# A change to a kernel

A Trainium2 kernel in raw Bass. Each change is traced through the code before it is run; then its result is given, and at the end why.

## The inputs

From the reference program:

~~~python
D_MODEL = 1024
BATCH = 1
SEQ = 256
DEPTH = 2
A_HEADS = 4
A_KEY_DIM = 128
A_VAL_DIM = 128
A_KEY_WIDTH = A_HEADS * A_KEY_DIM
A_WIDTH = A_HEADS * A_VAL_DIM
HGRN_CHUNK = 64
B_WIDTH = D_MODEL - A_WIDTH
B_BLOCKS = 8
B_BLOCK_DIM = B_WIDTH // B_BLOCKS
B_CONV = 4
RG_C = 8.0
C_HEADS = 16
C_HEAD_DIM = D_MODEL // C_HEADS
Q_BLOCK = 128
D_FF = 2816
FFN_CONV = 3
EPS = 1e-6
N_EVEN = (DEPTH + 1) // 2
N_ODD = DEPTH // 2
EVEN_SIZES = (A_KEY_WIDTH, A_KEY_WIDTH, A_WIDTH, A_WIDTH, B_WIDTH, B_WIDTH)
EVEN_IN = sum(EVEN_SIZES)
ODD_SIZES = (D_MODEL, D_MODEL, D_MODEL, C_HEADS)
ODD_IN = sum(ODD_SIZES)
N_MIXERS = 2
N_EVEN_2 = (DEPTH + 1) // 2
N_ODD_2 = DEPTH // 2
MLA_HEADS = 16
QK_NOPE = 64
QK_ROPE = 32
V_DIM = 64
Q_LORA = 384
KV_LORA = 256
MLA_IN = Q_LORA + KV_LORA + QK_ROPE
ROPE_THETA = 10000.0
NEG_INF = -1e30
S5_GROUP = 16
S5_GROUPS = D_MODEL // S5_GROUP
S5_STATE = 64
DT_MIN = 0.001
DT_MAX = 0.1
N_EXPERTS = 8
TOP_K = 2
D_FF_EXPERT = 3584
def setup_inputs(seed=0):
    out = dict(first_inputs(seed))
    for name, value in second_inputs(seed + 1).items():
        if name != "x":
            out[name + "_2"] = value
    return out
def setup_inputs(seed=0):
    import zlib
    import numpy as np
    out = dict(_drawn_inputs(seed))
    spreads = {}
    factors = {'hgrn_lb_logits': 4.924,
     'rg_ba': 8.0,
     'rg_bx': 8.0,
     'ffn_conv_b': 3.364,
     'mix_norm_2': 2.893,
     'mla_q_norm_2': 8.0,
     'mla_kv_norm_2': 5.224,
     's5_lambda_re_2': 64.0,
     's5_lambda_im_2': 26.824,
     's5_log_dt_2': 39.2,
     's5_b_re_2': 59.384,
     's5_b_im_2': 50.248,
     's5_c_re_2': 29.936,
     's5_c_im_2': 51.24,
     'ffn_norm_2': 3.825}
    for name, (base, spread) in spreads.items():
        noise = np.random.default_rng([zlib.crc32(name.encode()), seed]).standard_normal(out[name].shape)
        drawn = base * np.exp(spread * noise) if base else spread * noise
        out[name] = __import__('jax').numpy.asarray(drawn.astype(out[name].dtype))
    for name, factor in factors.items():
        out[name] = (out[name] * factor).astype(out[name].dtype)
    return out
~~~

## The kernel

This version passes the check below. Parts that the changes do not touch are left out, as marked.

~~~python
from contextlib import ExitStack
import numpy as np
import concourse.bass as bass
from concourse import mybir
P = 128
T = 256
D = 1024
KD = D // P
HEADS = 16
HD = D // HEADS
ROPE = 32
EPS = 1e-6
# ... lines 13 to 20 left out
EXPERTS = 8
FE = 3584
FE_TILES = FE // P
Q_LORA, KV_LORA = 384, 256
S5_TILES = 32
SLOTS = 4
SLOT = 6144
UNIT_TILES = 6
WORK = 4
HALF = SLOT // 2
HALVES = 7
SPREAD_AT, PLACE_AT, GATHER_AT = 2, 6, 10
CAP = 96
# ... lines 34 to 75 left out
FFN = {"ffn0": FF_TILES, "ffn1": FF_TILES, "ffn2": FF_TILES, "moe": EXPERTS * FE_TILES}
FT0, _t = {}, 0
for _name, _c in FFN.items():
    FT0[_name] = _t
# ... lines 80 to 122 left out
    def wait(self, n=None):
        self.eng.wait_ge(self.sem, self.n if n is None else n)
def build_program(nc, a):
    ctx = ExitStack()
    with ctx:
# ... lines 128 to 131 left out
        slots = [sb(f"slot{i}", [P, SLOT]) for i in range(SLOTS)]
# ... lines 133 to 145 left out
        wr = sb("wr", [P, KD, EXPERTS])
# ... lines 147 to 152 left out
        crowded = sb("crowded", [P, 1], mybir.dt.int32)
# ... lines 154 to 159 left out
        before = cst[:, CST["before"]:CST["before"] + P]
# ... lines 161 to 165 left out
        ps = ctx.enter_context(nc.psum_tensor("ps", [P, 8, 512], F32))
# ... lines 167 to 172 left out
        def y_sum(d):
            return ps[:, d // 5, d % 5 * CAP:d % 5 * CAP + CAP]
        def pair(f, k):
            return ps[:, 4 + f % 2 * 2 + k, 0:T]
# ... lines 177 to 187 left out
        sq_ready = sem("sq_ready")
        sum_ready = sem("sum_ready")
        rms_ready = sem("rms_ready")
        rstd_ready = sem("rstd_ready")
        tile_ready = sem("tile_ready")
        tile_taken = sem("tile_taken")
        up_ready = sem("up_ready")
        gate_init = sem("gate_init")
        gate_conv = sem("gate_conv")
        gate_act = sem("gate_act")
        val_init = sem("val_init")
        conv_step = sem("conv_step")
        hid_ready = sem("hid_ready")
        acc_ready = sem("acc_ready")
        mix_ready = sem("mix_ready")
        act_own, dve_own = sem("act_own"), sem("dve_own")
        hg = {n: sem("hg_" + n) for n in (
            "forget", "logf", "bcum", "decay", "exps", "gated", "vturned", "vtaken", "scores",
            "scopied", "masked", "kturned", "ktaken", "upd", "state", "out", "outtaken", "total",
            "root", "lbdiff", "lbexp")}
        rg = {n: sem("rg_" + n) for n in (
            "softplus", "rate", "conv", "product", "gates", "decay", "square", "root")}
        at = {n: sem("at_" + n) for n in (
            "flog", "fbias", "logsig", "c", "vtile", "vtaken", "scores", "max", "exp", "prob",
            "pturned", "eventaken", "oddtaken", "out", "posrow", "poscol", "reduced", "trig", "turned", "roped")}
        s5 = {n: sem("s5_" + n) for n in (
            "dt", "angle", "mag", "trig", "bbar", "bturned", "btaken", "steps", "turns", "phase", "sincos",
            "bu", "rotated", "turned", "sums", "state", "y", "ysum", "z")}
        rt = {n: sem("rt_" + n) for n in (
            "logits", "diff", "exp", "comb", "spread", "taken")}
        moe_loaded = [sem(f"moe_loaded{i}") for i in range(HALVES)]
        moe_free = sem("moe_free")
        mo = {n: sem("mo_" + n) for n in (
            "sel", "pos", "posm", "flag", "hturned", "htaken", "pick", "gathered", "xready", "place",
            "yetaken", "yturned", "yeready", "spread", "added", "weighted", "pturned")}
        out_turned, out_taken, out_stored = sem("out_turned"), sem("out_taken"), sem("out_stored")
        kh, lf, bc, eb, en, ed = (part(4 * i, 4) for i in range(6))
        qd, kd, ku, oo, rr = lf, en, ed, kh, bc
        st = part(24, 6)
        vt = vtok[0:CHUNK].rearrange("p a (b n) -> p (a b) n", n=P)
        kt = yT[0:CHUNK].rearrange("p a (b n) -> p (a b) n", n=P)
        sc = hT[0:CHUNK, 0:4].rearrange("p a n -> p (a n)")
        xc = part(30, 4).rearrange("p (a n) -> p a n", a=4)
        rm = part(34, 4).rearrange("p (a n) -> p a n", a=4)
        ra, gr_, gi_ = hT[:, 4:8], mixT[:, 4:8], sq[:, 4:8]
        gbuf, vbuf, hid = ([part(4 * k + i) for i in range(4)] for k in range(3))
        gnorm, vnorm = ([part(24 + 2 * k + i) for i in range(2)] for k in range(2))
        cum, fz, fa = (scr[0:HEADS, i * T:(i + 1) * T] for i in range(3))
        negc = scr[0:HEADS, 4 * T:4 * T + 3 * P]
        mraw = part(0, 6).rearrange("p (a n) -> p a n", a=6)
        mnorm = part(6, 5).rearrange("p (a n) -> p a n", a=5)
        qpe_raw = part(12, 4).rearrange("p (a n) -> p a n", a=4)
        kpe, cos, sin, ang, turns, red, mag_ = (part(16 + i) for i in range(7))
        posf = scr[0:1, 24 * T:25 * T]
        onesrow = scr[0:1, 25 * T:25 * T + P]
        tmp = part(30, 2).rearrange("p (a n) -> p a n", a=2)
        pbuf, pTs = ([scr[:, (at_ + 3 * i) * P:(at_ + 3 * i + 3) * P] for i in range(4)]
                     for at_ in (2 * 26, 2 * 32))
        fours = [part(4 * i, 4).rearrange("p (a n) -> p a n", a=4) for i in range(8)]
        sv = fours[0]
        ss, scs, sA, sB, sC, sD = zip(fours[1:7], (
            fours[7], proj[:, 16:20], mixT[:, 0:4], mixT[:, 4:8], proj[:, 8:12], proj[:, 12:16]))
        xg = [part(i, 3).rearrange("p (a n) -> p a n", a=KD) for i in (12, 29)]
        ye = part(18, 4)[0:CAP]
        pick = part(22)[:, 0:2 * CAP].rearrange("p (g n) -> p g n", g=2)
        weighted = part(17)[:, 0:2 * CAP].rearrange("p (g n) -> p g n", g=2)
        place = part(23)[0:CAP]
        ysum = part(26, 3).rearrange("p (a n) -> p a n", a=KD)
        posm = part(24)[:, 0:2 * 8].rearrange("p (g n) -> p g n", g=2)
        sel = part(25)[:, 0:2 * 8].rearrange("p (g n) -> p g n", g=2)
        s5p = part(34, 2).rearrange("p (a n) -> p a n", a=16)
        bexp = mixT[:].rearrange("p a n -> p (a n)").rearrange("p (r t c) -> p r t c", r=2, t=S5_TILES)
        bbar = proj[:, 8:16].rearrange("p a n -> p (a n)").rearrange("p (r t c) -> p r t c", r=2,
                                                                   t=S5_TILES)
        bT = vtok[:].rearrange("p r (q n) -> p r q n", n=P)
        cT = yT[:].rearrange("p a n -> p (a n)").rearrange("p (r q n) -> p r q n", r=2, q=KD)
        DT, LA, ANG, TRN, RED, MAG, SIN, ABS, COS, AR, AI, DEN, GR, GI, PHI, S1 = range(16)
        (LMAX, LD0, LD1, LD2, LSUM, LREC, LB, OML, SPA, SPE, SPL, SPM, SP4, SP8, LG0, LG1, MX0, MX1,
         IX0, IX1, CB0, CB1, GA, GB) = range(24)
        scale_of = {"fox": 1.0, "mla": float(np.float32((HD + ROPE) ** -0.5))}
# ... lines 268 to 273 stand in the diff
            sp.dma_start(proj[:, 0:8].rearrange("p a n -> p (a n)").rearrange(
                "p (g d) -> p g d", g=2), a["x"].rearrange("g p d -> p g d")).then_inc(x_loaded, 16)
            for dst, name in ((cst[:, :], "cst"), (vec[:, :], "vec"), (wf[:, :, :], "wf"),
                              (wr[:, :, :], "wr"), (rgw[:, :, :, :], "rgw"),
                              (pos_i[:, :], "positions")):
                sp.dma_start(dst, a[name]).then_inc(small_loaded, 16)
            for name in STREAM:
                sizes, u0, w = phase_units(name), UNIT0[name], a["w_" + name]
                def load(u, unit, name=name, sizes=sizes, w=w, u0=u0):
                    sp.wait_ge(slot_free, unit + u0 + 1)
                    sp.dma_start(slots[(u0 + u) % SLOTS][:, 0:sizes[u]],
                                 w[bass.ds(unit, 1), :, 0:sizes[u]].rearrange("o p n -> p (o n)")
                                 ).then_inc(slot_loaded[(u0 + u) % SLOTS], 16)
                fours = len(sizes) // SLOTS if name in FFN else 0
                if fours:
                    with sp.Fori(0, fours) as i:
                        for u in range(SLOTS):
                            load(u, i * SLOTS + u)
                for u in range(fours * SLOTS, len(sizes)):
                    load(u, u)
                if name == "ffn2":
                    sp.wait_ge(x_ready, 6 * KD)
# ... lines 296 to 312 stand in the diff
                    :, g * D:(g + 1) * D]).then_inc(out_stored, 16)
            sp.wait_ge(out_stored, 32)
        @block.gpsimd
        def _(pool):
            pool.memset(ones[:, :], 1.0).then_inc(cleared, 1)
            pool.memset(xbp[:, :, 0:3], 0.0).then_inc(cleared, 1)
            pool.wait_ge(hg["scopied"], 2)
            pool.affine_select(out=sc, in_=sc, pattern=[[0, 16], [1, CHUNK]], base=0,
                               channel_multiplier=-1, compare_op=ALU.is_ge, fill=0.0
                               ).then_inc(hg["masked"], 1)
            def phase(q):
                if q >= 2:
                    pool.wait_ge(s5["state"], q - 1)
                pool.wait_ge(s5["steps"], 4 * (q + 1))
                pool.tensor_scalar(ss[q % 2], sv, ROUND, -ROUND, ALU.add, ALU.add
                                   ).then_inc(s5["turns"], 1)
                pool.wait_ge(s5["turns"], q + 1)
                pool.tensor_tensor(sv, sv, ss[q % 2], ALU.subtract).then_inc(s5["phase"], 1)
            def difference(q):
                pool.wait_ge(s5["turned"], q + 1)
                pool.tensor_tensor(sC[q % 2], sC[q % 2], sD[q % 2], ALU.subtract
                                   ).then_inc(s5["sums"], 1)
            phase(0)
            for q in range(KD):
                difference(q)
                if q + 1 < KD:
                    phase(q + 1)
        @block.scalar
        def _(act):
            own = Order(act, act_own)
            def squares(name, src, ready, first, at_=0):
                for c in range(dict(NORMS)[name]):
                    act.wait_ge(ready, first + c + 1)
                    act.activation(sq[:, at_ + c], src[:, c], ACT.Square).then_inc(sq_ready, 1)
            def root(name):
                n = NORM_NO[name]
                act.wait_ge(sum_ready, n + 1)
                if n:
                    act.wait_ge(rstd_ready, n)
                act.activation(rms[:, :], sum_of(name), ACT.Sqrt, bias=EPS,
                               scale=1.0 / (P * dict(NORMS)[name])).then_inc(rms_ready, 1)
            def pre_norm(name):
                squares(name, xT, x_ready, (X_VERSION[name] - 1) * KD)
                root(name)
            def take(phase, i, dst, func=ACT.Copy, **kw):
                n = TILE0[phase] + i
                act.wait_ge(tile_ready, n + 1)
                src = ps[:, 2 + n % 2, 0:T] if phase == "s5_in" else work(n)
                act.activation(dst, src, func, **kw).then_inc(tile_taken, 1)
            def post_linear_norm(phase, name):
                for i in range(KD + 1):
                    if i < KD:
                        take(phase, i, yT[:, i])
                    if i:
                        act.wait_ge(tile_taken, TILE0[phase] + i)
                        act.activation(sq[:, i - 1], yT[:, i - 1], ACT.Square).then_inc(sq_ready, 1)
                root(name)
            def post_ffn_norm(no, name):
                for i in range(KD):
                    act.wait_ge(acc_ready, no * KD + i // 2 * 2 + 2)
                    act.activation(sq[:, i], acc(i), ACT.Square).then_inc(sq_ready, 1)
                root(name)
            def hgrn_rglru():
                for i in range(4):
                    take("even_in", i, proj[:, i], ACT.Silu)
                for i in range(4, 8):
                    take("even_in", i, proj[:, i], ACT.Sigmoid)
                for i in range(8, 12):
                    take("even_in", i, proj[:, i])
                for i in range(12, 16):
                    take("even_in", i, proj[:, i], ACT.Sigmoid)
                act.wait_ge(hg["forget"], 4)
                act.activation(lf, proj[:, 4:8].rearrange("p a n -> p (a n)"), ACT.Ln
                               ).then_inc(hg["logf"], 1)
                for i in range(16, 20):
                    take("even_in", i, xbp[:, i - 16, 3:3 + T])
                act.wait_ge(hg["bcum"], 4)
                act.activation(eb, bc, ACT.Exp).then_inc(hg["exps"], 1)
                act.activation(en, bc, ACT.Exp, scale=-1.0).then_inc(hg["exps"], 1)
                act.wait_ge(hg["decay"], 1)
# ... lines 393 to 476 left out
            def feed_forward(phase, conv):
                layer = {"ffn0": 0, "ffn1": 1}.get(phase, 0)
                def hidden(j, f, i):
                    n = f + FT0[phase]
                    if phase == "moe":
                        act.wait_ge(up_ready, 2 * n + 1)
                        act.activation(gbuf[j % 4], pair(j, 0), ACT.Silu).then_inc(gate_act, 1)
                        return
                    act.wait_ge(up_scaled, 2 * n + 1)
                    if not conv:
                        act.activation(gbuf[j % 4], gnorm[j % 2], ACT.Silu).then_inc(gate_act, 1)
                        return
                    bias = vec[:, bass.ds(VEC["ffn_conv_b"] + layer * 2 * FF_TILES + f, 1)]
                    tap = vec[:, bass.ds(VEC["ffn_conv_w"] + (layer * 3 + 2) * 2 * FF_TILES + f, 1)]
                    bias_v = vec[:, bass.ds(VEC["ffn_conv_b"] + (layer * 2 + 1) * FF_TILES + f, 1)]
                    tap_v = vec[:, bass.ds(
                        VEC["ffn_conv_w"] + ((layer * 3 + 2) * 2 + 1) * FF_TILES + f, 1)]
                    act.activation(gbuf[j % 4], gnorm[j % 2], ACT.Identity, bias=bias, scale=tap
                                   ).then_inc(gate_init, 1)
                    act.wait_ge(gate_conv, n + 1)
                    act.activation(gbuf[j % 4], gbuf[j % 4], ACT.Gelu_apprx_tanh
                                   ).then_inc(gate_act, 1)
                    act.wait_ge(up_scaled, 2 * n + 2)
                    act.activation(vbuf[j % 4], vnorm[j % 2], ACT.Identity, bias=bias_v,
                                   scale=tap_v).then_inc(val_init, 1)
                loops = (FFN[phase] - (4 if phase == "ffn2" else 0)) // 4
                with act.Fori(0, loops) as i:
                    for j in range(4):
                        hidden(j, i * 4 + j, i)
                for f in range(loops * 4, FFN[phase]):
                    hidden(f, f, 0)
                    if phase == "ffn2" and f in (FFN[phase] - 6, FFN[phase] - 5):
                        s5_parameters(f - (FFN[phase] - 6))
            def s5_parameters(k):
                if k == 0:
                    act.activation(s5p[:, DT], v("log_dt", 0, 32), ACT.Exp).then_inc(s5["dt"], 1)
                    return
                act.wait_ge(s5["angle"], 1)
                act.activation(s5p[:, MAG], s5p[:, LA], ACT.Exp).then_inc(s5["mag"], 1)
                act.activation(s5p[:, SIN], s5p[:, RED], ACT.Sin).then_inc(s5["trig"], 1)
                own.mark(act.activation(s5p[:, ABS], s5p[:, RED], ACT.Abs))
                own.wait()
                act.activation(s5p[:, COS], s5p[:, ABS], ACT.Sin, scale=-1.0,
                               bias=float(np.pi / 2)).then_inc(s5["trig"], 1)
            def mla():
                pre_norm("m0")
                for i in range(6):
                    take("mla_in", i, mraw[:, i])
                squares("mq", mraw, tile_taken, TILE0["mla_in"])
                squares("mkv", mraw[:, 3:5], tile_taken, TILE0["mla_in"] + 3, at_=3)
                root("mq")
                act.wait_ge(at["reduced"], 1)
                act.activation(sin, red, ACT.Sin).then_inc(at["trig"], 1)
                own.mark(act.activation(mag_, red, ACT.Abs))
                own.wait()
                act.activation(cos, mag_, ACT.Sin, scale=-1.0, bias=float(np.pi / 2)
                               ).then_inc(at["trig"], 1)
                root("mkv")
                for i in range(8):
                    take("mla_uq", i, proj[:, i])
                for i in range(8, 12):
                    take("mla_uq", i, qpe_raw[:, i - 8])
                for i in range(8):
                    take("mla_uk", i, proj[:, 8 + i])
                take_values(4)
                attention("mla")
                for i in range(KD):
                    take("mla_o", i, yT[:, i])
            def s5_mixer():
                pre_norm("m2")
                def steps(q):
                    if q:
                        act.wait_ge(s5["phase"], q)
                    for j in range(4):
                        act.activation(sv[:, j], time_row, ACT.Copy,
                                       scale=s5p[:, PHI, 4 * q + j:4 * q + j + 1]
                                       ).then_inc(s5["steps"], 1)
                def sincos(q):
                    act.wait_ge(s5["phase"], q + 1)
                    act.activation(ss[q % 2], sv, ACT.Sin, scale=TWO_PI_SAFE
                                   ).then_inc(s5["sincos"], 1)
                    own.mark(act.activation(scs[q % 2], sv, ACT.Abs))
                    own.wait()
                    act.activation(scs[q % 2], scs[q % 2], ACT.Sin, scale=-TWO_PI_SAFE,
                                   bias=float(np.pi / 2)).then_inc(s5["sincos"], 1)
                    act.wait_ge(s5["sincos"], 2 * q + 2)
                    if q + 1 < KD:
                        steps(q + 1)
                act.wait_ge(s5["angle"], 2)
                steps(0)
                for b in range(4):
                    act.wait_ge(s5["bturned"], b + 1)
                    act.activation(vtok[:, b // 2, (b % 2) * 512:(b % 2) * 512 + 512],
                                   ps[:, 4 + b, :], ACT.Copy).then_inc(s5["btaken"], 1)
                for q in range(KD):
                    take("s5_in", q, proj[:, q])
                    sincos(q)
                for q in range(KD):
                    act.wait_ge(s5["ysum"], q + 1)
                    act.activation(hT[:, q], sq[:, q], ACT.Gelu_apprx_tanh).then_inc(s5["z"], 1)
                for j in range(KD):
# ... lines 578 to 589 stand in the diff
                    for b in range(4):
                        act.wait_ge(rt["spread"], b + 1)
                        act.activation(mixT[:, 2 * b:2 * b + 2].rearrange("p a n -> p (a n)"),
                                       ps[:, b, :], ACT.Copy).then_inc(rt["taken"], 1)
                    feed_forward("moe", False)
                with act.Else():
                    experts_gathered()
            def router():
                pre_norm("m3")
                act.wait_ge(rt["diff"], 2)
                act.activation(tiny[:, GA:GA + 1, 0:2], tiny[:, GA:GA + 1, 0:2], ACT.Exp
                               ).then_inc(rt["exp"], 1)
                for b in range(4):
                    act.wait_ge(mo["hturned"], b + 1)
                    act.activation(vtok[:, b // 2, (b % 2) * 512:(b % 2) * 512 + 512],
                                   ps[:, 4 + b, :], ACT.Copy).then_inc(mo["htaken"], 1)
            act.wait_ge(small_loaded, 16 * 6)
            act.wait_ge(hg["lbdiff"], 3)
            act.activation(tiny[:, LD0:LD0 + 3, 0:4], tiny[:, LD0:LD0 + 3, 0:4], ACT.Exp
                           ).then_inc(hg["lbexp"], 1)
            own.mark(act.activation(tiny[:, SPA, 0:4], v("rg_lambda", 0, 4), ACT.Abs))
            own.wait()
            own.mark(act.activation(tiny[:, SPE, 0:4], tiny[:, SPA, 0:4], ACT.Exp, scale=-1.0))
            own.wait()
            act.activation(tiny[:, SPL, 0:4], tiny[:, SPE, 0:4], ACT.Ln, bias=1.0
                           ).then_inc(rg["softplus"], 1)
            pre_norm("n0")
            hgrn_rglru()
            post_linear_norm("even_out", "n1")
            pre_norm("n2")
            feed_forward("ffn0", True)
            post_ffn_norm(0, "n3")
            pre_norm("n4")
            fox()
            post_linear_norm("odd_out", "n5")
            pre_norm("n6")
            feed_forward("ffn1", True)
            post_ffn_norm(1, "n7")
            mla()
            pre_norm("m1")
            feed_forward("ffn2", False)
            s5_mixer()
            router()
            experts()
            pre_norm("mf")
            for b in range(4):
                act.wait_ge(out_turned, b + 1)
                act.activation(proj[:, 2 * b:2 * b + 2].rearrange("p a n -> p (a n)"), ps[:, b, :],
                               ACT.Copy).then_inc(out_taken, 1)
        @block.tensor
        def _(pe):
            def need(phase, u):
                n = UNIT0[phase] + u
                pe.wait_ge(slot_loaded[n % SLOTS], LOADED[n])
                return slots[n % SLOTS]
            def total(name, at_=0):
                tiles = dict(NORMS)[name]
                if NORM_NO[name]:
                    pe.wait_ge(rms_ready, NORM_NO[name])
                for c in range(tiles):
                    pe.wait_ge(sq_ready, SQ0[name] + max(c, 1) + 1)
                    m = pe.matmul(sum_of(name), ones[:, :], sq[:, at_ + c], start=c == 0,
                                  stop=c == tiles - 1, skip_group_check=True)
                m.then_inc(sum_ready, 1)
            def linear(phase, src, ready, first, some=None, ring=WORK, bank0=4):
                tiles, k = LINEAR[phase]
                per = UNIT_TILES if k == KD else tiles
                for i in some or range(tiles):
                    n = TILE0[phase] + i
                    if i % per == 0 or some:
                        w = need(phase, i // per)
                    if n >= ring:
                        pe.wait_ge(tile_taken, n - ring + 1)
                    for c in range(k):
                        if i == 0:
                            pe.wait_ge(ready, first + c + 1)
                        o = ((i % per) * k + c) * P
                        m = pe.matmul(ps[:, bank0 + n % ring, 0:T], w[:, o:o + P], src[:, c],
                                      start=c == 0, stop=c == k - 1, skip_group_check=True)
                    m.then_inc(tile_ready, 1)
# ... lines 670 to 672 left out
            def feed_forward(phase):
                n_ft = FFN[phase]
                def up(f, i):
                    u, half = f // FT_UNIT, f % FT_UNIT
                    n = UNIT0[phase] + u
                    w = slots[n % SLOTS]
                    if half == 0:
                        pe.wait_ge(slot_loaded[n % SLOTS], LOADED[n] + i * 16)
                    for k in range(2):
                        for c in range(KD):
                            o = ((k * FT_UNIT + half) * KD + c) * P
                            m = pe.matmul(pair(f, k), w[:, o:o + P], hT[:, c], start=c == 0,
                                          stop=c == KD - 1, skip_group_check=True)
                        m.then_inc(up_ready, 1)
                def down(f, i, first=False, last=False):
                    u, half = f // FT_UNIT, f % FT_UNIT
                    w = slots[(UNIT0[phase] + u) % SLOTS]
                    pe.wait_ge(hid_ready, i * 8 + (FT0[phase] + f + 1))
# ... lines 691 to 701 left out
                for c in range(KD):
                    pe.wait_ge(h_ready, H0[LATE[phase]] + c + 1)
                    for k in range(2):
                        o = (k * FT_UNIT * KD + c) * P
                        m = pe.matmul(pair(0, k), w[:, o:o + P], hT[:, c], start=c == 0,
                                      stop=c == KD - 1, skip_group_check=True)
                        if c == KD - 1:
                            m.then_inc(up_ready, 1)
# ... lines 710 to 713 left out
                with pe.Fori(0, loops) as i:
# ... lines 715 to 969 left out
            def half_slot(f, e):
                h = f % HALVES
                pe.wait_ge(moe_loaded[h], e * (16 * FE_TILES // HALVES) + 16 * (f // HALVES + 1))
                return slots[h // 2][:, h % 2 * HALF:(h % 2 + 1) * HALF]
            def experts_dense():
                for e in range(EXPERTS):
# ... lines 976 to 985 left out
                with pe.Fori(0, EXPERTS) as e:
                    def up(f):
                        w = half_slot(f, e)
                        for k in range(2):
                            for c in range(KD):
                                o = (k * KD + c) * P
                                m = pe.matmul(pair(f, k), w[:, o:o + P], hT[:, c], start=c == 0,
                                              stop=c == KD - 1, skip_group_check=True)
                            m.then_inc(up_ready, 1)
                    def down(f):
                        h = f % HALVES
                        pe.wait_ge(hid_ready, e * FE_TILES + (FT0["moe"] + f + 1))
                        for d in range(KD):
                            o = h % 2 * HALF + (2 * KD + d) * P
                            m = pe.matmul(acc(d), slots[h // 2][:, o:o + P], hid[f % 4],
                                          start=False, stop=False, skip_group_check=True)
                        m.then_inc(moe_free, 1)
                    up(0)
                    for f in range(FE_TILES):
                        if f + 1 < FE_TILES:
                            up(f + 1)
                        down(f)
                pe.wait_ge(moe_free, HALVES + EXPERTS * FE_TILES)
                pe.sem_inc(acc_ready, KD)
            def experts_gathered():
                def gather(e, bank0):
                    pe.wait_ge(mo["pick"], 2 * e + 2)
                    for b in range(2):
                        for k in range(4):
                            c = 4 * b + k
                            for g in range(2):
                                for s in range(0, P, STRIP):
                                    m = pe.matmul(ps[s:s + STRIP, bank0 + b, k * CAP:(k + 1) * CAP],
# ... lines 1019 to 1022 left out
                def turn_sums(e):
                    pe.wait_ge(mo["yetaken"], 2 * e + 2)
                    for d in range(KD):
                        m = pe.transpose(ps[0:CAP, 2 + d // 4, d % 4 * P:d % 4 * P + P], ysum[:, d],
# ... lines 1027 to 1029 left out
                def turn_place(e):
                    pe.wait_ge(mo["weighted"], 2 * e + 2)
                    pe.wait_ge(mo["added"], e * KD + 2)
                    for g in range(2):
                        m = pe.transpose(ps[0:CAP, 2, g * P:(g + 1) * P], weighted[:, g], ident)
# ... lines 1035 to 1043 left out
                def up(e, f):
# ... lines 1045 to 1047 left out
                    for k in range(2):
                        for c in range(KD):
                            for s in range(0, P, STRIP):
                                o = (k * KD + c) * P + s
                                m = pe.matmul(pair(f, k)[s:s + STRIP, 0:CAP],
                                              w[:, o:o + STRIP], xg[e % 2][:, c], start=c == 0,
                                              stop=c == KD - 1, skip_group_check=True)
                        m.then_inc(up_ready, 1)
                def down(e, f):
                    h = f % HALVES
                    pe.wait_ge(hid_ready, e * FE_TILES + FT0["moe"] + f + 1)
                    if f == 0 and e:
                        pe.wait_ge(mo["yetaken"], 2 * e)
                    for d in range(KD):
                        for s in range(0, P, STRIP):
                            o = h % 2 * HALF + (2 * KD + d) * P + s
                            m = pe.matmul(y_sum(d)[s:s + STRIP], slots[h // 2][:, o:o + STRIP],
                                          hid[f % 4][:, 0:CAP], start=f == 0 and d % 5 == 0,
                                          stop=f == FE_TILES - 1, skip_group_check=True)
                    m.then_inc(moe_free, 1)
                gather(0, 4)
                up(0, 0)
                for e in range(EXPERTS):
                    for f in range(FE_TILES):
                        if f + 1 < FE_TILES:
                            up(e, f + 1)
                        elif e + 1 < EXPERTS:
# ... lines 1075 to 1082 left out
                        if f == GATHER_AT and e + 1 < EXPERTS:
# ... lines 1084 to 1086 left out
                turn_sums(EXPERTS - 1)
                for d in range(KD):
                    spread(EXPERTS - 1, d)
            def experts():
                pe.sem_inc(moe_free, HALVES)
                pe.wait_ge(rt["comb"], 2)
                pe.wait_ge(mo["flag"], 1)
                pe.wait_ge(mo["posm"], 2)
                pe.wait_ge(mo["htaken"], 4)
                with pe.If(pe.value_load(crowded[0:1, 0:1], min_val=0, max_val=1) == 1):
                    experts_dense()
                with pe.Else():
# ... lines 1099 to 1137 left out
        def _(dve):
# ... lines 1139 to 1296 left out
            def feed_forward(phase, conv):
# ... lines 1298 to 1300 left out
                def taps(k, f, half):
                    return vec[:, bass.ds(
# ... lines 1303 to 1312 left out
                def hidden(j, f, cb):
                    n, g, u = f + FT0[phase], gbuf[j % 4], vbuf[j % 4]
                    if cb is None:
                        for half, scaled in enumerate((gnorm, vnorm)):
                            dve.wait_ge(up_ready, 2 * n + half + 1)
                            dve.tensor_tensor(scaled[j % 2], pair(j, half), rstd[:, :], ALU.mult
# ... lines 1319 to 1325 left out
                    elif cb is not None:
                        dve.wait_ge(up_ready, 2 * n + 2)
                        dve.tensor_tensor(u, pair(j, 1), cb, ALU.mult).then_inc(conv_step, 1)
                        dve.wait_ge(conv_step, n - FT0["moe"] + (3 * FT0["ffn2"] + 1))
# ... lines 1330 to 1332 left out
                    dve.wait_ge(gate_act, n + 1)
                    dve.tensor_tensor(hid[j % 4], g, u, ALU.mult).then_inc(hid_ready, 1)
                if phase == "moe":
                    with dve.Fori(0, EXPERTS) as e:
                        with dve.Fori(0, FE_TILES // 4) as i:
                            for j in range(4):
                                hidden(j, e * FE_TILES + i * 4 + j,
                                       mixT[:, bass.ds(e, 1), :].rearrange("p o n -> p (o n)"))
# ... lines 1341 to 1346 left out
                with dve.Fori(0, loops) as i:
# ... lines 1348 to 1482 left out
            def router():
# ... lines 1484 to 1514 left out
                dve.tensor_scalar(crowded[:, :], tiny[:, LMAX, 0:1], float(CAP), None, ALU.is_gt
                                  ).then_inc(mo["flag"], 1)
# ... lines 1517 to 1524 left out
            def experts_gathered():
                count = cst[:, CST["time"] + T // 2:CST["time"] + T // 2 + CAP]
# ... lines 1527 to 1530 left out
                def take_input(e, bank0):
                    for b in range(2):
                        dve.wait_ge(mo["gathered"], 2 * e + b + 1)
                        dve.tensor_copy(xg[e % 2][:, 4 * b:4 * b + 4],
                                        ps[:, bank0 + b, 0:4 * CAP].rearrange(
# ... lines 1536 to 1541 left out
                def hidden(e, f):
                    n = e * FE_TILES + FT0["moe"] + f
                    dve.wait_ge(up_ready, 2 * n + 2)
                    dve.wait_ge(gate_act, n + 1)
                    dve.tensor_tensor(hid[f % 4][:, 0:CAP], gbuf[f % 4][:, 0:CAP],
                                      pair(f, 1)[:, 0:CAP], ALU.mult).then_inc(hid_ready, 1)
                def take_sums(e):
                    dve.wait_ge(moe_free, HALVES + (e + 1) * FE_TILES)
                    for d, n in ((0, 5), (5, 3)):
                        dve.tensor_copy(ysum[:, d:d + n], ps[:, d // 5, 0:n * CAP].rearrange(
                            "p (a n) -> p a n", a=n)).then_inc(mo["yetaken"], 1)
                def take_turned(e):
                    for b in range(2):
                        dve.wait_ge(mo["yturned"], 2 * e + b + 1)
                        dve.tensor_copy(ye[:, b * 512:(b + 1) * 512], ps[0:CAP, 2 + b, :]
# ... lines 1557 to 1563 left out
                for e in range(EXPERTS):
                    for f in range(FE_TILES):
# ... lines 1566 to 1571 left out
                        if f == PLACE_AT - 2:
# ... lines 1573 to 1575 left out
                            if e + 1 < EXPERTS:
                                dve.wait_ge(mo["gathered"], 2 * e + 2)
                                picks(e + 1)
                        if f == PLACE_AT:
                            dve.wait_ge(mo["pturned"], e + 1)
                            dve.tensor_copy(place, ps[0:CAP, 2, 0:T]).then_inc(mo["place"], 1)
                        if f == GATHER_AT and e + 1 < EXPERTS:
                            take_input(e + 1, 2)
                    take_sums(e)
                take_turned(EXPERTS - 1)
                for d in range(KD):
                    add(EXPERTS - 1, d)
                dve.wait_ge(mo["added"], 2 + EXPERTS * KD)
                dve.sem_inc(x_ready, KD)
            def experts():
                dve.sem_inc(mo["added"], 2)
                with dve.If(dve.value_load(crowded[0:1, 0:1], min_val=0, max_val=1) == 1):
                    dve.wait_ge(rt["taken"], 4)
                    feed_forward("moe", False)
                    add_accumulated(3)
                with dve.Else():
# ... lines 1597 to 1640 left out
            dve.wait_ge(mo["flag"], 1)
# ... lines 1642 to 1662 left out
def layouts(i):
# ... lines 1664 to 1691 left out
    w = np.empty((EXPERTS, FE_TILES, P, 3, KD, P), np.float32)
    for k, name in enumerate(("moe_w_gate_2", "moe_w_up_2")):
        w[:, :, :, k] = i[name][0].reshape(EXPERTS, KD, P, FE_TILES, P).transpose(0, 3, 2, 1, 4)
    w[:, :, :, 2] = i["moe_w_down_2"][0].reshape(EXPERTS, FE_TILES, P, KD, P)
    f["w_moe"] = w.reshape(EXPERTS * FE_TILES, P, HALF)
    f["wr"] = i["moe_w_router_2"][0].reshape(KD, P, EXPERTS).transpose(1, 0, 2)
# ... lines 1698 to 1754 left out
~~~

## The check

Each version is built for the chip and then run in the instruction-level simulator with its race detector on. The run must end, and the outputs must be finite and agree with the reference within bounds. A version can fail by a data race, a semaphore race, a deadlock, NaN or inf, wrong values, a read of memory that it has not written, or a refusal by the build. The simulator fills memory that was never written with NaN and refuses most reads of bytes that still belong to an earlier tile.

## Change 1, to the kernel above

~~~diff
--- before.py
+++ after.py
@@ -268,6 +268,10 @@
         at0 = {"fox": 0, "mla": HEADS}
         mix_at = {"fox": KD, "mla": 2 * KD}
         mix0 = {"even_out": 0, "odd_out": KD, "mla_o": 2 * KD}
+        def half_of(h):
+            return slots[h // 2][:, h % 2 * HALF:(h % 2 + 1) * HALF]
+        def w_half(unit):
+            return a["w_moe"][bass.ds(unit, 1)].rearrange("o p n -> p (o n)")
         block = ctx.enter_context(nc.Block())
         @block.sync
         def _(sp):
@@ -296,17 +300,22 @@
                     sp.dma_start(cT, a["s5_cT"]).then_inc(s5_loaded, 16)
                     sp.dma_start(bexp, a["s5_b"]).then_inc(s5_loaded, 16)
             def load_half(h, unit):
-                sp.dma_start(slots[h // 2][:, h % 2 * HALF:(h % 2 + 1) * HALF],
-                             a["w_moe"][bass.ds(unit, 1)].rearrange("o p n -> p (o n)")
-                             ).then_inc(moe_loaded[h], 16)
+                sp.dma_start(half_of(h), w_half(unit)).then_inc(moe_loaded[h], 16)
             for h in range(HALVES):
                 sp.wait_ge(slot_free, SLOTS + max(n for n in range(len(LOADED))
                                                   if n % SLOTS == h // 2) + 1)
                 load_half(h, h)
-            with sp.Fori(1, EXPERTS * FE_TILES // HALVES) as i:
-                for h in range(HALVES):
-                    sp.wait_ge(moe_free, i * HALVES + h + 1)
-                    load_half(h, i * HALVES + h)
+            sp.wait_ge(mo["flag"], 1)
+            with sp.If(sp.value_load(crowded[0:1, 0:1], min_val=0, max_val=1) == 1):
+                with sp.Fori(1, EXPERTS * FE_TILES // HALVES) as i:
+                    for h in range(HALVES):
+                        sp.wait_ge(moe_free, i * HALVES + h + 1)
+                        load_half(h, i * HALVES + h)
+            with sp.Else():
+                with sp.Fori(1, EXPERTS * FE_TILES // HALVES) as i:
+                    for h in range(0, HALVES, 2):
+                        sp.wait_ge(moe_free, i * HALVES + h + 1)
+                        load_half(h, i * HALVES + h)
             for g in range(2):
                 sp.wait_ge(out_taken, 2 * (g + 1))
                 sp.dma_start(a["out"][g], proj[:, 0:8].rearrange("p a n -> p (a n)")[
@@ -578,12 +587,25 @@
                     take("s5_glu", 2 * j, mixT[:, j])
                     take("s5_glu", 2 * j + 1, sq[:, j], ACT.Sigmoid)
             def experts_gathered():
-                with act.Fori(0, EXPERTS * FE_TILES // 4) as i:
-                    for j in range(4):
-                        n = i * 4 + (FT0["moe"] + j)
-                        act.wait_ge(up_ready, 2 * n + 1)
-                        act.activation(gbuf[j][:, 0:CAP], pair(j, 0)[:, 0:CAP], ACT.Silu
-                                       ).then_inc(gate_act, 1)
+                def activate(e, f):
+                    act.wait_ge(up_ready, 2 * (e * FE_TILES + (FT0["moe"] + f)) + 1)
+                    act.activation(gbuf[f % 4][:, 0:CAP], pair(f % 4, 0)[:, 0:CAP], ACT.Silu
+                                   ).then_inc(gate_act, 1)
+                def load(e, f):
+                    act.wait_ge(moe_free, e * FE_TILES + (HALVES + f + 1))
+                    act.dma_start(half_of(f % HALVES), w_half(e * FE_TILES + (HALVES + f))
+                                  ).then_inc(moe_loaded[f % HALVES], 16)
+                activate(0, 0)
+                with act.Fori(0, EXPERTS - 1) as e:
+                    for f in range(FE_TILES):
+                        activate(e, f + 1)
+                        if f % HALVES % 2:
+                            load(e, f)
+                for f in range(FE_TILES):
+                    if f:
+                        activate(EXPERTS - 1, f)
+                    if f and f - 1 < FE_TILES - HALVES and (f - 1) % HALVES % 2:
+                        load(EXPERTS - 1, f - 1)
             def experts():
                 act.wait_ge(mo["flag"], 1)
                 with act.If(act.value_load(crowded[0:1, 0:1], min_val=0, max_val=1) == 1):
~~~

### Trace

1. Hunks in order.
- Hunk 1 adds `half_of(h)`, a view of `slots[h // 2]`, and `w_half(unit)`, a view of DRAM `w_moe`.
- Hunk 2 rewrites `load_half` with them. On SP it adds `sp.wait_ge(mo["flag"], 1)`, a `value_load` of `crowded` and an If/Else. The Else loads only halves 0, 2, 4, 6. Semaphores: `moe_free`, `moe_loaded[h]`.
- Hunk 3 rewrites ACT's `experts_gathered`: `activate(e, f)` (`gbuf`, `pair`, `up_ready`, `gate_act`) and `load(e, f)`, a DMA from the ACT queue into halves 1, 3, 5.

2. Are the views the same bytes? `half_of(h)` returns `slots[h // 2][:, h % 2 * HALF:(h % 2 + 1) * HALF]`, word for word the removed destination. HALF is 3072; half 1 is slot 0 columns 3072..6143, half 0 is columns 0..3071, disjoint. `w_half(unit)` is the removed source. The first seven loads still pass Python ints, as before. Both names are defined before the block functions that use them.

3. SP branch: who writes `crowded` first? DVE's `dve.tensor_scalar(crowded[:, :], ...).then_inc(mo["flag"], 1)` does, and SP waits for flag 1 before its `value_load`. Partition 0 is inside the [P, 1] tile. PE, ACT and DVE load the same word with the same bounds, so all engines take the same side. No printed line writes `crowded` again. The Trainium skill does not say that SP lacks a register load; SP already runs register loops and waits.

4. Can the flag wait starve anything? It stands after the seven initial loads. Previously the next SP item was a wait for `moe_free` 8, which needs `pe.sem_inc(moe_free, HALVES)` and one down. That down follows `pe.wait_ge(mo["flag"], 1)` in PE's `experts()`. So SP already waited for something later than the flag, and the inputs of the router (`wr`, the s5 loads) are queued earlier. No cycle comes from it.

5. Coverage of units in the Else. SP: i = 1 gives units 7, 9, 11, 13 with waits 8, 10, 12, 14; i = 31 gives 217, 219, 221, 223. 223 is the last of 224.
ACT: `moe_free >= e * FE_TILES + (HALVES + f + 1)`, unit `e * 28 + 7 + f`, half `f % 7`. Since 28 is a multiple of 7, the unit modulo 7 equals f modulo 7.
- e = 0: f = 1, 3, 5, 8, ... give units 8, 10, 12, 15 into halves 1, 3, 5, 1.
- e = 3, f = 26: unit 117, half 5; 117 = 16 * 7 + 5.
- e = 6, f = 26: unit 201, half 5.
- The Fori runs e = 0..6 with f = 1, 8, 15, 22 for half 1: 28 loads. The tail e = 7 has f - 1 = 1, 8, 15: 3 more. Total 31, plus the first by SP, 32 = 224 / 7. Halves 3 and 5 likewise (3, 10, 17, 24 and 5, 12, 19, 26; the tail ends at 19, unit 222).
The condition `f - 1 < FE_TILES - HALVES` stops at 20, so no unit beyond 223 is read.

6. Is a half overwritten while PE still reads it? Unit n goes where unit n - 7 was. `moe_free` is 7 + (n - 7) + 1 = n + 1 once down of unit n - 7 is complete, and ACT's wait is exactly e*28 + 7 + f + 1 = n + 1. The increment sits on the last matmul of down, and up for the same unit is earlier in PE order; the Trainium skill's TensorE page states that matmuls complete in program order. The DMA is issued behind the wait on ACT's sequencer. The overwrite is ordered.

7. Can two DMAs on `moe_loaded[1]`, one from SP and one from ACT, mix their sixteen increments? The skill's DMA page warns that two in-flight DMAs on one semaphore can satisfy a wait early. Unit 1 by SP raises it to 16; PE's `half_slot` waits for 16 before up of unit 1; down of unit 1 raises `moe_free` to 9; only then does ACT issue unit 8. The same chain holds for each later pair: unit 8 must reach 32 before ACT issues unit 15. One DMA per half is in flight. In the dense branch ACT issues none, and SP keeps all seven.
For e = 1, f = 1, the wait is 64 + 16 = 80, which is five loads: units 1, 8, 15, 22, 29. Unit 29 is `load(0, 22)`. The values agree.

8. `activate` by hand. `activate(0, 0)`, then e = 0, f = 0 gives `activate(0, 1)`; f = 27 gives `activate(0, 28)`, waiting `2 * (FT0 + 28) + 1`, expert 1's tile 0, with `gbuf[0]` and `pair(0, 0)`. As 28 % 4 = 0, the buffer and bank match DVE's `gbuf[f % 4]` at f = 0 of the next expert. At e = 6, f = 27 that is expert 7's tile 0, and the tail skips f = 0. Count: 1 + 7 * 28 + 27 = 224 increments of `gate_act`, in the old order. The old loop had the same wait before the same write of `gbuf`; ACT runs later than before, never earlier, relative to `up_ready`.

9. Deadlock through ACT's new block: `load(e, f)` holds ACT until down(e, f). Down needs `hid_ready` for f, from `hidden(e, f)`, which needs `gate_act` of f and up of f. `activate(e, f)` was issued earlier, and even `activate(e, f + 1)` is before `load(e, f)`. Might PE require the gate of f + 2 before down(f)? That gate needs up(f + 2), which PE issues in the next trip of `for f`, after `up(e, f + 1)`. The expert change is in lines 1075 to 1082 and the call of down in lines 1084 to 1086, left out; up itself begins with lines 1045 to 1047, also left out. For the pair ring of two banks, up(f + 2) can require at most the readers of tile f, whose gate ACT has done.

10. Does `activate(e, f + 1)` block in turn? It needs up(e, f + 1), which needs unit f + 1 loaded. For an odd half that is `load(e, f - 6)`, issued six tiles earlier. For f = 1 of e = 1: up(1, 2) needs half 2, from SP; SP's waits are for downs in order 0, 2, 4, 6, each at least seven tiles back. For f = 26, `load(e, 26)` waits for down 26, which precedes up(e + 1, 0) needed by `activate(e, 28)`. The side work on DVE (`picks`, `take_input`, `take_sums`) waits on PE. At e = 7, f = 2: `activate(7, 2)`, then `load(7, 1)`. No circle appears.

11. Operand legality. ACT is one of the two HWDGE engines in the skill's DMA page. Source and destination are fp32 [128, 3072] to SBUF, without cast or PSUM. The row is 12 KiB, so descriptor counts are far below 65,535. The register offset `e * 28 + c` has the form of SP's `i * 7 + h`, and its largest Fori value is 202, inside 224. ACT's activations touch `gbuf` and PSUM, not the slots, so the DMA's neighbours share no bytes.

12. Weighing. The units are partitioned exactly, thresholds match the old ones, buffers rotate equally and no wait circle is found. The riskiest new access is ACT's DMA into half 1, 3 or 5, and `act.wait_ge(moe_free, e * FE_TILES + (HALVES + f + 1))` closes it. What remains open is small: unseen builder limits and the left-out PE lines. The forecast is a pass.

Verdict before the run: it passes the check (chance of passing: 90 in 100).

### Result

The version passed the check.

## Why change 1 passed

A near version failed with a data race:

~~~text
PsumBankConflict: PSUM bank conflict (core 0): PE WRITE(ps) and the earlier Activation READ(ps) both use PSUM bank 6, partitions 0-31, and nothing orders them: the earlier instruction is Activation instruction #617 and engine PE is only synchronized with Activation instructions through #616.
Prior Instruction I-1837 : ACT Activation wait:S[up_ready]>=R[Activation_tmp_1834] out=[dt.float32@scr_set+256:[[9728, 128], [1, 96]]] in=[dt.float32@ps_set+3072:[[4096, 128], [1, 96]], 0, 1, 0] func=ActivationFunctionType.Silu  update:S[gate_act]++1
[cut]
~~~

From that version to this one:

~~~diff
--- before.py
+++ after.py
@@ -588,20 +588,23 @@
                     take("s5_glu", 2 * j + 1, sq[:, j], ACT.Sigmoid)
             def experts_gathered():
-                def activate(i, h):
-                    act.wait_ge(up_ready, 2 * (i * HALVES + (FT0["moe"] + h)) + 1)
-                    act.activation(gbuf[h % 4][:, 0:CAP], pair(h % 4, 0)[:, 0:CAP], ACT.Silu
+                def activate(e, f):
+                    act.wait_ge(up_ready, 2 * (e * FE_TILES + (FT0["moe"] + f)) + 1)
+                    act.activation(gbuf[f % 4][:, 0:CAP], pair(f % 4, 0)[:, 0:CAP], ACT.Silu
                                    ).then_inc(gate_act, 1)
-                def load(i, h):
-                    act.wait_ge(moe_free, i * HALVES + (HALVES + h + 1))
-                    act.dma_start(half_of(h), w_half(i * HALVES + (HALVES + h))
-                                  ).then_inc(moe_loaded[h], 16)
+                def load(e, f):
+                    act.wait_ge(moe_free, e * FE_TILES + (HALVES + f + 1))
+                    act.dma_start(half_of(f % HALVES), w_half(e * FE_TILES + (HALVES + f))
+                                  ).then_inc(moe_loaded[f % HALVES], 16)
                 activate(0, 0)
-                with act.Fori(0, EXPERTS * FE_TILES // HALVES - 1) as i:
-                    for h in range(HALVES):
-                        activate(i, h + 1)
-                        if h % 2:
-                            load(i, h)
-                for h in range(1, HALVES):
-                    activate(EXPERTS * FE_TILES // HALVES - 1, h)
+                with act.Fori(0, EXPERTS - 1) as e:
+                    for f in range(FE_TILES):
+                        activate(e, f + 1)
+                        if f % HALVES % 2:
+                            load(e, f)
+                for f in range(FE_TILES):
+                    if f:
+                        activate(EXPERTS - 1, f)
+                    if f and f - 1 < FE_TILES - HALVES and (f - 1) % HALVES % 2:
+                        load(EXPERTS - 1, f - 1)
             def experts():
                 act.wait_ge(mo["flag"], 1)
~~~

`activate(e, f)` names its buffers with `f % 4` but its tile with `e * FE_TILES + (FT0["moe"] + f)`. The two agree only because FE_TILES is 28, a multiple of 4 (and of HALVES, 7, so `f % HALVES` also names the right half).

The near version looped over HALVES: the tile was `i * HALVES + (FT0["moe"] + h)`, the buffers `gbuf[h % 4]` and `pair(h % 4, 0)`. Seven is not a multiple of 4, nor of the 2 that `pair` rotates by. `activate(1, 1)` waits for tile 8, which lies in bank 4, yet reads `pair(1, 0)`, bank 6, and writes `gbuf[1]`.

The message fits. `ps_set+3072` is 6 times 512, bank 6, and `scr_set+256` is `gbuf[1]`. The PE write is likely up of tile 9; the message does not name it. The wait on `up_ready` reaches no further than tile 8, and by the message PE is synchronized with Activation only through #616, one short of this read, so nothing orders the read against that write.

That unordered sharing of a PSUM bank is refused comes from the message; the Trainium skill's PSUM page adds that on trn2 such a collision raises an error and colliding reads return wrong data. The near version on a chip: not run.

The trace in hindsight. The forecast was right. Step 8 decided it: it tests that expert 1's tile 0 lands in `gbuf[0]` and `pair(0, 0)` "As 28 % 4 = 0", the property that the near version lacked. Steps 5 to 7 close the loads: 31 by ACT plus one by SP for each odd half.

Step 11 is false in "its largest Fori value is 202": at e = 6 the last load is f = 26, since 27 % 7 is 6, so the value is 6 * 28 + 7 + 26 = 201, as step 5 has it. The bound of 224 still holds.

Step 9 rested on left-out PE lines for the wait before up, and step 10 partly on the same order. The pass settles the doubts about deadlock and builder limits for this run.

To carry over. When a loop is regrouped so that a local index picks rotating buffers or banks while a global index sets the wait, check that the group length is a multiple of every rotation, here 2, 4 and 7, and test the tiles of the second group up to the first one that the second trip names: in the near version tile 7, named `activate(0, 7)`, still lands right, and `activate(1, 1)` is the first to go wrong.
